# A change to a kernel

A Trainium2 kernel in raw Bass. Each change is traced through the code before it is run; then its result is given, and at the end why.

## The inputs

From the reference program:

~~~python
D_MODEL = 1024
BATCH = 1
SEQ = 512
DEPTH = 1
HEAD_DIM = 64
N_HEADS = D_MODEL // HEAD_DIM
MIX_WIDTH = N_HEADS * HEAD_DIM
N_HEADS_MOBA = N_HEADS // 4
N_HEADS_SB = N_HEADS // 4
N_HEADS_DIL = N_HEADS - N_HEADS_MOBA - N_HEADS_SB
MOBA_BLOCK = 256
MOBA_TOPK = 3
MOBA_QCHUNK = 32
SB_QBLOCK = 128
DIL_CONFIGS = ((128, 1), (512, 4), (2048, 16))
N_GROUPS = 4
EXPERTS_PER_GROUP = 4
MOE_TOPK = 2
D_EXPERT = D_MODEL // 4
NORM_EPS = 1e-6
NEG_INF = -1e30
kernel_name = "hymba_moba_stickbreak_dilated_hmoe"
_drawn_inputs = setup_inputs
def setup_inputs(seed: int = 0) -> dict:
    key = jax.random.key(seed)
    ks = jax.random.split(key, 16)
    f32 = jnp.float32
    D = D_MODEL
    def nrm(k, shape, scale):
        return jax.random.normal(k, shape, f32) * scale
    return {
        "x": nrm(ks[0], (BATCH, SEQ, D), 1.0),
        "ln1_g": 1.0 + nrm(ks[1], (DEPTH, D), 0.02),
        "w_in": nrm(ks[2], (DEPTH, D, 3 * MIX_WIDTH), D ** -0.5),
        "mix_norm_g": 1.0 + nrm(ks[3], (DEPTH, MIX_WIDTH), 0.02),
        "w_out": nrm(ks[4], (DEPTH, MIX_WIDTH, D), MIX_WIDTH ** -0.5),
        "ln2_g": 1.0 + nrm(ks[5], (DEPTH, D), 0.02),
        "w_group_router": nrm(ks[6], (DEPTH, D, N_GROUPS), D ** -0.5),
        "b_group_router": nrm(ks[7], (DEPTH, N_GROUPS), 0.01),
        "w_expert_router": nrm(ks[8], (DEPTH, N_GROUPS, D, EXPERTS_PER_GROUP), D ** -0.5),
        "b_expert_router": nrm(ks[9], (DEPTH, N_GROUPS, EXPERTS_PER_GROUP), 0.01),
        "w_gate": nrm(ks[10], (DEPTH, N_GROUPS, EXPERTS_PER_GROUP, D, D_EXPERT), D ** -0.5),
        "w_up": nrm(ks[11], (DEPTH, N_GROUPS, EXPERTS_PER_GROUP, D, D_EXPERT), D ** -0.5),
        "w_down": nrm(ks[12], (DEPTH, N_GROUPS, EXPERTS_PER_GROUP, D_EXPERT, D), D_EXPERT ** -0.5),
        "final_norm_g": 1.0 + nrm(ks[13], (D,), 0.02),
    }
def setup_inputs(seed=0):
    import zlib
    import numpy as np
    out = dict(_drawn_inputs(seed))
    spreads = {}
    factors = {'mix_norm_g': 3.708,
     'ln2_g': 3.196,
     'b_group_router': 8.0,
     'b_expert_router': 7.798,
     'final_norm_g': 2.746}
    for name, (base, spread) in spreads.items():
        noise = np.random.default_rng([zlib.crc32(name.encode()), seed]).standard_normal(out[name].shape)
        drawn = base * np.exp(spread * noise) if base else spread * noise
        out[name] = __import__('jax').numpy.asarray(drawn.astype(out[name].dtype))
    for name, factor in factors.items():
        out[name] = (out[name] * factor).astype(out[name].dtype)
    return out
~~~

## The kernel

This version passes the check below. Parts that the changes do not touch are left out, as marked.

~~~python
import concourse.bass as bass
from concourse import mybir
from contextlib import ExitStack
P = 128
SEQ, D = 512, 1024
HEADS, HD = 16, 64
TILES = SEQ // P
KC = D // P
PAIRS = HEADS // 2
SOFT_PAIRS = 6
GROUPS, PER_GROUP = 4, 4
EXPERTS = GROUPS * PER_GROUP
DE = D // 4
RC = DE // P
ROUTES = GROUPS + EXPERTS
TOPK = 2
SLOT_TURNS = SEQ // P
EPS = 1e-6
NEG = -1e30
UNITS = 2 * TILES
SETS = 4
EXPERT_TURNS = EXPERTS // SETS
WORDS = KC * 2 * DE + RC * D
COLS = SLOT_TURNS * EXPERTS
BIG = 1 << 20
SLOPES = [2.0 ** (-8.0 * (i + 1) / 4) for i in range(4)] + [2.0 ** (-8.0 * (i + 1) / 8) for i in range(8)]
MIX_GROUPS = [(0, 2), (2, 6), (6, 8)]
class Tally:
    def __init__(self, eng, sem):
        self.eng, self.sem, self.n, self.offset = eng, sem, 0, None
    def now(self):
        return self.n if self.offset is None else self.offset + self.n
    def mark(self, ins):
        ins.then_inc(self.sem, 1)
        self.n += 1
        return self.now()
    def wait(self, value=None):
        self.eng.wait_ge(self.sem, self.now() if value is None else value)
    def step(self, ins):
        self.mark(ins)
        self.wait()
    def enter(self, turn, per):
        self.first, self.per, self.offset = self.n, per, turn * per
    def leave(self, turns):
        assert self.n - self.first == self.per, (self.n - self.first, self.per)
        self.n, self.offset = self.first + turns * self.per, None
def decoder_layer(nc, x, gain1, w_qkv, gain_mix, w_out, gain2, w_route, b_route, w_expert, gain_final, out):
    F32, I32 = mybir.dt.float32, mybir.dt.int32
    U32 = mybir.dt.uint32
    ALU, ACT = mybir.AluOpType, mybir.ActivationFunctionType
    ctx = ExitStack()
    with ctx:
        def sb(name, shape, dt=F32):
            return ctx.enter_context(nc.sbuf_tensor(name, shape, dt))
        def sem(name):
            return ctx.enter_context(nc.semaphore(name))
        x_rows = sb("x_rows", [P, TILES, D])
        gain_row = sb("gain_row", [P, D])
        front = sb("front", [P, KC * SEQ + 3 * KC * P])
        hT = front[:, 0:KC * SEQ].rearrange("p (c t) -> p c t", c=KC)
        w_pair = front[:, KC * SEQ:].rearrange("p (s c m) -> p s c m", s=3, c=KC)
        set0, set1 = sb("set0", [P, WORDS]), sb("set1", [P, WORDS])
        mixer_w = sb("mixer_w", [P, PAIRS * D])
        wo = mixer_w[:, :].rearrange("p (c n) -> p c n", c=PAIRS)
        attn = sb("attn", [P, WORDS])
        sets = [set0[:, :], set1[:, :], mixer_w[:, 0:WORDS], attn[:, :]]
        o_all = sb("o_all", [P, PAIRS, SEQ])
        wide = sb("wide", [P, 2 * TILES * SEQ])
        at = [0]
        def part(region, words):
            at[0] += words
            return region[:, at[0] - words:at[0]]
# ... lines 73 to 80 left out
        SB_W = [SEQ - P * j for j in range(TILES)]
        SB_AT = [sum(SB_W[:j]) for j in range(TILES)]
        sb_n = sum(SB_W)
        soft = [wide[:, a * sb_n:(a + 1) * sb_n] for a in range(2)]
        stick = [wide[:, 2 * sb_n:3 * sb_n], attn[:, 0:sb_n]]
        h_rows = o_all[:, :, :].rearrange("p c t -> p (c t)").rearrange("p (t d) -> p t d", t=TILES)
        h2_rows = wide[:, :].rearrange("p (t d) -> p t d", t=TILES)
        h2T = front[:, 0:2 * D].rearrange("p (r c s) -> p r c s", r=2, c=KC)
        at[0] = 0
        x_slot = part(front, SETS * D).rearrange("p (r d) -> p r d", r=SETS)
        xT = part(front, 2 * D).rearrange("p (r c s) -> p r c s", r=2, c=KC)
        actT = part(front, 2 * DE).rearrange("p (r c s) -> p r c s", r=2, c=RC)
        assert at[0] <= KC * SEQ + 3 * KC * P
        y_slot = wide[:, :].rearrange("p (r d) -> p r d", r=SETS)
        o_flat = o_all[:, :, :].rearrange("p c t -> p (c t)")
        at[0] = 0
        act_t = part(o_flat, 4 * DE).rearrange("p (r f) -> p r f", r=4)
        slot_hot = part(o_flat, TOPK * TILES * P).rearrange("p (k t s) -> p k t s", k=TOPK, t=TILES)
        place_hot = part(o_flat, TOPK * TILES * COLS).rearrange("p (k t n) -> p k t n", k=TOPK, t=TILES)
        y_pairs = [set0[:, 0:2 * D], set0[:, 2 * D:4 * D], set1[:, 0:2 * D], set1[:, 2 * D:4 * D]]
        ident, ones = sb("ident", [P, P]), sb("ones", [P, P])
        neg_tri, neg_ones, before = sb("neg_tri", [P, P]), sb("neg_ones", [P, P]), sb("before", [P, P])
        slope = sb("slope", [P, 2 * SOFT_PAIRS])
# ... lines 104 to 135 left out
        dve_tick, pool_tick = sb("dve_tick", [1, UNITS]), sb("pool_tick", [1, 2 * SETS])
        fullest = sb("fullest", [1, 4])
        turns_i = sb("turns_i", [1, 2], I32)
        bank = [ctx.enter_context(nc.psum_tensor(f"bank{i}", [P, 512], F32)) for i in range(8)]
        S, T, O_BANK, PQ, PK, PV = bank[0:2], bank[2:4], bank[4], bank[5], bank[6], bank[7]
        h2_dram = nc.dram_tensor("h2_dram", [SEQ, D], F32).ap()
        y_dram = nc.dram_tensor("y_dram", [SEQ * TOPK, D], F32).ap()
        x_in, gain_in, small_in = [sem(f"x_in{t}") for t in range(TILES)], sem("gain_in"), sem("small_in")
        wqk_in, wv_in, wo_in = sem("wqk_in"), sem("wv_in"), sem("wo_in")
        expert_in = [sem(f"expert_in{b}") for b in range(SETS)]
        pool_own, act_own, dve_own, end_own, act_end = (sem(n) for n in ("pool_own", "act_own", "dve_own", "end_own", "act_end"))
        consts_ready, squares_done, gain1_used = sem("consts_ready"), sem("squares_done"), sem("gain1_used")
        iota_ready, count_ready, log_ready = sem("iota_ready"), sem("count_ready"), sem("log_ready")
        rows_ready, turned, hT_ready = sem("rows_ready"), sem("turned"), sem("hT_ready")
        q_done, k_done, v_done = sem("q_done"), sem("k_done"), sem("v_done")
        qk_ready, v_ready = sem("qk_ready"), sem("v_ready")
        score_done, biased, exp_done, normed = sem("score_done"), sem("biased"), sem("exp_done"), sem("normed")
        prob_turned, probT_ready, pv_done, o_ready = sem("prob_turned"), sem("probT_ready"), sem("pv_done"), sem("o_ready")
        z_done, abs_done, ln_done, soft_ready = sem("z_done"), sem("abs_done"), sem("ln_done"), sem("soft_ready")
# ... lines 155 to 170 left out
        def _(sp):
            for t in range(TILES):
                sp.dma_start(x_rows[:, t, :], x[t * P:(t + 1) * P, :]).then_inc(x_in[t], 16)
            sp.dma_start(gain_row[:, :], gain1.partition_broadcast(P)).then_inc(gain_in, 16)
            def load_qk(n):
                sp.dma_start(w_pair[:, 0:2, :, :], w_qkv[n, :, 0:2 * KC * P]
                             .rearrange("p (s c m) -> p s c m", s=2, c=KC)).then_inc(wqk_in, 16)
            def load_v(n):
                sp.dma_start(w_pair[:, 2, :, :], w_qkv[n, :, 2 * KC * P:3 * KC * P]
                             .rearrange("p (c m) -> p c m", c=KC)).then_inc(wv_in, 16)
            load_qk(0)
            load_v(0)
            sp.dma_start(gain_m[:, :], gain_mix).then_inc(small_in, 16)
            sp.dma_start(wr[:, :, :], w_route.rearrange("p (c n) -> p c n", c=KC)).then_inc(small_in, 16)
            sp.dma_start(br[:, :], b_route).then_inc(small_in, 16)
            sp.dma_start(wo, w_out.rearrange("p (c n) -> p c n", c=PAIRS)).then_inc(wo_in, 16)
            sp.wait_ge(rows_ready, TILES)
            sp.dma_start(gain_row[:, :], gain2.partition_broadcast(P)).then_inc(gain_in, 16)
            sp.wait_ge(k_done, 1)
            load_qk(1)
            sp.wait_ge(v_done, 1)
            load_v(1)
            for b in range(2):
                sp.dma_start(sets[b], w_expert[b]).then_inc(expert_in[b], 16)
            with sp.Fori(2, PAIRS) as n:
                sp.wait_ge(k_done, n)
                load_qk(n)
                sp.wait_ge(v_done, n)
                load_v(n)
            sp.wait_ge(mixed, TILES * 2)
            sp.dma_start(sets[2], w_expert[2]).then_inc(expert_in[2], 16)
            sp.dma_start(sets[3], w_expert[3]).then_inc(expert_in[3], 16)
            for t in range(TILES):
                sp.wait_ge(h2_ready, t + 1)
# ... lines 205 to 209 left out
            with sp.Fori(1, turns) as it:
                for b in range(SETS):
                    sp.wait_ge(y_done, it * (2 * SETS) + (2 * b + 2 - 2 * SETS))
                    sp.dma_start(sets[b], w_expert[(it % EXPERT_TURNS) * SETS + b, :, :]).then_inc(expert_in[b], 16)
            for b in range(SETS):
                sp.wait_ge(scattered[b], turns * 16)
            for t in range(TILES):
                sp.dma_start(y_pairs[t], y_dram[t * P * TOPK:(t + 1) * P * TOPK, :]
                             .rearrange("(p k) d -> p (k d)", k=TOPK)).then_inc(y_in[t], 16)
            for t in range(TILES):
                sp.wait_ge(out_ready, t + 1)
# ... lines 221 to 224 left out
        def _(pool):
            own = Tally(pool, pool_own)
            pool.memset(ident[:, :], 0.0).then_inc(pool_own, 1)
            pool.memset(neg_tri[:, :], -1.0).then_inc(pool_own, 1)
            pool.memset(before[:, :], 1.0).then_inc(pool_own, 1)
# ... lines 230 to 268 left out
            def gather(it, b):
                own.step(pool.tensor_copy(gather_at[:, b:b + 1], slot_of[:, bass.ds(it * SETS + b, 1)]))
                if not isinstance(it, int):
                    pool.tensor_tensor(pool_tick[:, b:b + 1], ones[0:1, 0:1], ones[0:1, 0:1], ALU.add)
                pool.indirect_dma_start(out=x_slot[:, b, :], out_offset=None, in_=h2_dram,
                                        in_offset=bass.IndirectOffsetOnAxis(ap=gather_at[:, b:b + 1].bitcast(U32), axis=0),
                                        bounds_check=last_token, oob_is_err=False).then_inc(gathered[b], 16)
            def scatter(it, b):
                pool.wait_ge(y0_copied, it * SETS + b + 1)
                pool.wait_ge(y1_copied, it * SETS + b + 1)
                own.step(pool.tensor_copy(scatter_at[:, b:b + 1], slot_to[:, bass.ds(it * SETS + b, 1)]))
                pool.tensor_tensor(pool_tick[:, SETS + b:SETS + b + 1], ones[0:1, 0:1], ones[0:1, 0:1], ALU.add)
                pool.indirect_dma_start(out=y_dram, out_offset=bass.IndirectOffsetOnAxis(ap=scatter_at[:, b:b + 1].bitcast(U32), axis=0),
                                        in_=y_slot[:, b, :], in_offset=None,
                                        bounds_check=last_row, oob_is_err=False).then_inc(scattered[b], 16)
# ... lines 284 to 292 left out
        def _(pe):
            pe.wait_ge(consts_ready, 1)
            pe.wait_ge(rows_ready, TILES)
            for c in range(KC):
                if c >= 2:
                    pe.wait_ge(hT_ready, c - 1)
                for t in range(TILES):
                    mm = pe.transpose(S[c % 2][:, t * P:(t + 1) * P], h_rows[:, t, c * P:(c + 1) * P], ident[:, :])
                mm.then_inc(turned, 1)
            def project_T(dst, s, done):
                for c in range(KC):
                    mm = pe.matmul(dst[:, :], w_pair[:, s, c, :], hT[:, c, :], start=(c == 0), stop=(c == KC - 1))
                mm.then_inc(done, 1)
            def project_v(n):
                pe.wait_ge(wv_in, n * 16 + 16)
                for t in range(TILES):
                    for c in range(KC):
                        mm = pe.matmul(PV[:, t * P:(t + 1) * P], hT[:, c, t * P:(t + 1) * P], w_pair[:, 2, c, :],
                                       start=(c == 0), stop=(c == KC - 1))
                mm.then_inc(v_done, 1)
            pe.wait_ge(hT_ready, KC)
            pe.wait_ge(wqk_in, 16)
            project_T(PQ, 0, q_done)
            project_T(PK, 1, k_done)
            def scores(n, u):
                a, i = divmod(u, TILES)
                w = (i + 1) * P
                if u >= 2:
                    pe.wait_ge(biased, n * UNITS + (u - 1))
                h = slice(a * HD, (a + 1) * HD)
                pe.matmul(S[u % 2][:, 0:w], qT[h, i * P:w], kT[h, 0:w], start=True, stop=True).then_inc(score_done, 1)
            def turn(n, u):
                a, i = divmod(u, TILES)
                pe.wait_ge(normed, n * UNITS + (u + 1))
                if u >= 2:
                    pe.wait_ge(probT_ready, n * UNITS + (u - 1))
                for j in range(i + 1):
                    mm = pe.transpose(T[u % 2][:, j * P:(j + 1) * P], prob[:, u % 4, j * P:(j + 1) * P], ident[:, :])
                mm.then_inc(prob_turned, 1)
            def values(n, a, src, ready):
                ready()
                pe.wait_ge(v_ready, n + 1)
                if a == 0:
                    pe.wait_ge(o_ready, n + 1)
                for j in range(TILES):
                    mm = pe.matmul(O_BANK[a * HD:(a + 1) * HD, j * P:SEQ], v_tok[:, j, a * HD:(a + 1) * HD], src(j),
                                   start=(j == 0), stop=(j == TILES - 1), skip_group_check=True)
                mm.then_inc(pv_done, 1)
            with pe.Fori(0, SOFT_PAIRS) as n:
                pe.wait_ge(qk_ready, 2 * n + 2)
                for u in range(UNITS):
                    scores(n, u)
                    if u == 1:
                        project_v(n)
                    if u >= 2:
                        turn(n, u - 2)
                    if u == 6:
                        values(n, 0, lambda j: probT[:, 0, j, j * P:SEQ],
                               lambda: pe.wait_ge(probT_ready, n * UNITS + TILES))
                pe.wait_ge(wqk_in, 16 * n + 32)
                project_T(PQ, 0, q_done)
                turn(n, UNITS - 2)
                project_T(PK, 1, k_done)
                turn(n, UNITS - 1)
                values(n, 1, lambda j: probT[:, 1, j, j * P:SEQ],
                       lambda: pe.wait_ge(probT_ready, n * UNITS + UNITS))
            Z = bank[0:4]
            def stick_z(n, a):
                g = 2 * (n - SOFT_PAIRS) + a
                h = slice(a * HD, (a + 1) * HD)
                for j in reversed(range(TILES)):
                    if g >= 1:
                        pe.wait_ge(stick_exp, (g - 1) * TILES + TILES - j)
                    pe.matmul(Z[j][:, 0:SB_W[j]], kT[h, j * P:(j + 1) * P], qT[h, j * P:SEQ], start=True, stop=False,
                              skip_group_check=True).then_inc(z_done, 1)
            def stick_tail(n, a):
                g = 2 * (n - SOFT_PAIRS) + a
                for j in reversed(range(TILES)):
                    pe.wait_ge(soft_ready, g * TILES + TILES - j)
                    for jj in reversed(range(j, TILES)):
                        mm = pe.matmul(Z[j][:, (jj - j) * P:SB_W[j]], (neg_tri if jj == j else neg_ones)[:, :],
                                       soft[a][:, SB_AT[jj]:SB_AT[jj] + SB_W[jj]], start=False, stop=(jj == j),
                                       skip_group_check=True)
                    mm.then_inc(stick_sum, 1)
            for n in range(SOFT_PAIRS, PAIRS):
                g = 2 * (n - SOFT_PAIRS)
                pe.wait_ge(qk_ready, 2 * n + 2)
                stick_z(n, 0)
                project_v(n)
                stick_tail(n, 0)
                stick_z(n, 1)
                if n + 1 < PAIRS:
                    pe.wait_ge(wqk_in, 16 * (n + 2))
                    project_T(PQ, 0, q_done)
                    project_T(PK, 1, k_done)
                for a in range(2):
                    if a == 1:
                        stick_tail(n, 1)
# ... lines 391 to 397 left out
            def turn_h2(t):
                pe.wait_ge(h2_ready, t + 1)
                for c in range(KC):
                    if c % 4 == 0 and t:
                        pe.wait_ge(h2T_ready, 2 * t - 1 + c // 4)
                    mm = pe.transpose(S[c // 4][:, (c % 4) * P:(c % 4 + 1) * P], h2_rows[:, t, c * P:(c + 1) * P], ident[:, :])
                    if c % 4 == 3:
                        mm.then_inc(turned2, 1)
            def route(t):
                o = bank[2][:, t * ROUTES:(t + 1) * ROUTES]
                pe.matmul(o, ones[0:1, :], br[:, :], start=True, stop=False)
                for c in range(KC):
                    if c % 4 == 0:
                        pe.wait_ge(h2T_ready, 2 * t + 1 + c // 4)
                    mm = pe.matmul(o, h2T[:, t % 2, c, :], wr[:, c, :], start=False, stop=(c == KC - 1))
                mm.then_inc(routed, 1)
            pe.wait_ge(wo_in, 16)
            pe.wait_ge(small_in, 48)
            pe.wait_ge(y_ready, PAIRS)
            for t in range(TILES):
                for half in range(2):
# ... lines 419 to 446 left out
            XT, GU, AT, Y = bank[0:2], bank[2:4], bank[4], bank[5:7]
            def turn_rows(it, b):
                pe.wait_ge(gathered[b], it * 16 + 16)
                for c in range(KC):
                    if c % 4 == 0 and not (isinstance(it, int) and it + b == 0):
                        pe.wait_ge(xT_ready, it * (2 * SETS) + 2 * b - 1 + c // 4)
                    mm = pe.transpose(XT[c // 4][:, (c % 4) * P:(c % 4 + 1) * P], x_slot[:, b, c * P:(c + 1) * P], ident[:, :])
                mm.then_inc(xT_done, 1)
            def gate_up(it, b, half):
                w = sets[b][:, 0:KC * 2 * DE].rearrange("p (c f) -> p c f", c=KC)
                if half == 0:
                    pe.wait_ge(expert_in[b], it * 16 + 16)
                    if not (isinstance(it, int) and b < 2):
                        pe.wait_ge(act_ready, it * SETS + b - 1)
                pe.wait_ge(xT_ready, it * (2 * SETS) + 2 * b + half + 1)
                for c in range(half * 4, half * 4 + 4):
                    mm = pe.matmul(GU[b % 2][:, :], xT[:, b % 2, c, :], w[:, c, :], start=(c == 0), stop=(c == KC - 1))
                if half:
                    mm.then_inc(gu_done, 1)
            def turn_act(it, b):
                pe.wait_ge(act_ready, it * SETS + b + 1)
                for c in range(RC):
                    mm = pe.transpose(AT[:, c * P:(c + 1) * P], act_t[:, 3, c * P:(c + 1) * P], ident[:, :])
                mm.then_inc(actT_done, 1)
            def down(it, b):
                w = sets[b][:, KC * 2 * DE:].rearrange("p (c d) -> p c d", c=RC)
                pe.wait_ge(actT_ready, it * SETS + b + 1)
                for half in range(2):
                    if not (isinstance(it, int) and it * SETS + b == 0):
                        pe.wait_ge((y0_copied, y1_copied)[half], it * SETS + b)
                    for c in range(RC):
                        mm = pe.matmul(Y[half][:, :], actT[:, b % 2, c, :], w[:, c, half * 512:(half + 1) * 512],
                                       start=(c == 0), stop=(c == RC - 1))
                    mm.then_inc(y_done, 1)
            def expert_step(it, b, first=False):
                before = (it, b - 1) if b else (it - 1, SETS - 1)
                gate_up(it, b, 0)
                if not first:
                    turn_act(*before)
                gate_up(it, b, 1)
                turn_rows(*((it, b + 1) if b + 1 < SETS else (it + 1, 0)))
                if not first:
                    down(*before)
# ... lines 490 to 501 left out
        def _(act):
            own = Tally(act, act_own)
            act.preload_act_table_set("natural_log_exp_and_others")
            def root(v, r, wait, done):
                wait()
                own.step(act.activation(r, v, ACT.Ln))
                act.activation(r, r, ACT.Exp, scale=-0.5).then_inc(done, 1)
            for t in range(TILES):
                act.wait_ge(x_in[t], 16)
                act.activation(h_rows[:, t, :], x_rows[:, t, :], ACT.Square, accum_out=ss[:, t:t + 1]).then_inc(squares_done, 1)
            root(var[:, :], rs[:, :], lambda: act.wait_ge(root_in, 1), root_ready)
            for c in range(KC):
                act.wait_ge(turned, c + 1)
                act.activation(hT[:, c, :], S[c % 2][:, :], ACT.Copy).then_inc(hT_ready, 1)
            act.wait_ge(count_ready, 1)
            act.activation(log_count[:, 1, :], count, ACT.Ln).then_inc(count_ready, 1)
            def evac_q(n):
                act.wait_ge(q_done, n + 1)
                act.activation(qT, PQ[:, :], ACT.Copy, scale=HD ** -0.5).then_inc(qk_ready, 1)
            def evac_k(n):
                act.wait_ge(k_done, n + 1)
                act.activation(kT, PK[:, :], ACT.Copy).then_inc(qk_ready, 1)
            evac_q(0)
            evac_k(0)
            def exponent(n, u):
                a, i = divmod(u, TILES)
                w = (i + 1) * P
                act.wait_ge(biased, n * UNITS + (u + 1))
                act.activation(prob[:, u % 4, 0:w], prob[:, u % 4, 0:w], ACT.Exp, bias=neg_max[:, u:u + 1], scale=-1.0,
                               accum_out=den[:, u:u + 1]).then_inc(exp_done, 1)
            def store_T(n, u):
                a, i = divmod(u, TILES)
                act.wait_ge(prob_turned, n * UNITS + (u + 1))
                act.activation(probT[:, a, 0:i + 1, i * P:(i + 1) * P],
                               T[u % 2][:, 0:(i + 1) * P].rearrange("p (j q) -> p j q", q=P), ACT.Copy).then_inc(probT_ready, 1)
            with act.Fori(0, SOFT_PAIRS) as n:
                for u in range(UNITS):
                    exponent(n, u)
                    if u >= 2:
                        store_T(n, u - 2)
                evac_q(n + 1)
                store_T(n, UNITS - 2)
                evac_k(n + 1)
                store_T(n, UNITS - 1)
            for n in range(SOFT_PAIRS, PAIRS):
                for a in range(2):
# ... lines 548 to 557 left out
                        cols = stick[a][:, SB_AT[j]:SB_AT[j] + SB_W[j]]
                        act.wait_ge(stick_sum, g * TILES + TILES - j)
                        act.activation(cols, bank[j][:, 0:SB_W[j]], ACT.Exp).then_inc(stick_exp, 1)
                    if a == 1 and n + 1 < PAIRS:
                        evac_q(n + 1)
                        evac_k(n + 1)
            for n in range(PAIRS):
                act.wait_ge(o_ready, n + 2)
                if n == 0:
                    act.wait_ge(pv_done, 2 * PAIRS)
                act.activation(probT[:, n // TILES, n % TILES, :], o_all[:, n, :], ACT.Square).then_inc(sq_ready, 1)
            for g in range(3):
                root((kT, qT, bias[:, 0, :])[g], prob[:, g, :],
                     lambda g=g: act.wait_ge(root_in, 2 + g), root_ready)
            def evac_h2T(t):
                for half in range(2):
                    act.wait_ge(turned2, 2 * t + half + 1)
                    act.activation(h2T[:, t % 2, 4 * half:4 * half + 4, :],
                                   bank[half][:, :].rearrange("p (c s) -> p c s", c=4), ACT.Copy).then_inc(h2T_ready, 1)
            for t in range(TILES):
                act.wait_ge(x1_ready, 2 * t + 2)
# ... lines 579 to 592 left out
            def evac_xT(it, b):
                act.wait_ge(xT_done, it * SETS + b + 1)
                for half in range(2):
                    act.activation(xT[:, b % 2, 4 * half:4 * half + 4, :],
                                   bank[half][:, :].rearrange("p (c s) -> p c s", c=4), ACT.Copy).then_inc(xT_ready, 1)
            def silu_exp(it, b):
                act.wait_ge(gu_done, it * SETS + b + 1)
                if not (isinstance(it, int) and it * SETS + b == 0):
                    act.wait_ge(act_ready, it * SETS + b)
                act.activation(act_t[:, 0, :], bank[2 + b % 2][:, 0:DE], ACT.Exp, scale=-1.0).then_inc(sig_ready, 1)
            def evac_actT(it, b):
                act.wait_ge(actT_done, it * SETS + b + 1)
                act.activation(actT[:, b % 2, :, :], bank[4][:, 0:DE].rearrange("p (c s) -> p c s", c=RC),
                               ACT.Copy).then_inc(actT_ready, 1)
            def evac_y0(it, b):
                act.wait_ge(y_done, it * (2 * SETS) + 2 * b + 1)
                if not isinstance(it, int):
                    act.wait_ge(scattered[b], it * 16)
                act.activation(y_slot[:, b, 0:512], bank[5][:, :], ACT.Copy).then_inc(y0_copied, 1)
            def expert_step(it, b, first=False):
                before = (it, b - 1) if b else (it - 1, SETS - 1)
                if not first:
                    evac_actT(*before)
                silu_exp(it, b)
                evac_xT(*((it, b + 1) if b + 1 < SETS else (it + 1, 0)))
                if not first:
                    evac_y0(*before)
# ... lines 620 to 628 left out
            for t in range(TILES):
                act.wait_ge(x2_ready, TOPK * (t + 1))
                act.activation(h2_rows[:, t, :], x_rows[:, t, :], ACT.Square, accum_out=ss[:, t:t + 1]).then_inc(sq2_done, 1)
                root(var[:, t:t + 1], rs[:, t:t + 1], lambda: act.wait_ge(root_in, 9 + t), root_ready)
        @block.vector
        def _(dve):
            own = Tally(dve, dve_own)
            roots = [0]
            def variance(v, total, n):
                dve.tensor_scalar(v, total, 1.0 / n, EPS, ALU.mult, ALU.add).then_inc(root_in, 1)
            def refine(v, r, tmp):
                roots[0] += 1
                dve.wait_ge(root_ready, roots[0])
                own.step(dve.tensor_tensor(tmp, r, r, ALU.mult))
                own.step(dve.tensor_tensor(tmp, tmp, v, ALU.mult))
                own.step(dve.tensor_scalar(tmp, tmp, -0.5, 1.5, ALU.mult, ALU.add))
                own.step(dve.tensor_tensor(r, r, tmp, ALU.mult))
# ... lines 646 to 650 left out
            for t in range(TILES):
                dve.scalar_tensor_tensor(out=h_rows[:, t, :], in0=x_rows[:, t, :], scalar=rs[:, t:t + 1], in1=gain_row[:, :],
                                         op0=ALU.mult, op1=ALU.mult).then_inc(rows_ready, 1)
            dve.wait_ge(iota_ready, 4 + len(SLOPES))
            own.step(dve.tensor_scalar(count, neg_dist, float(-P), None, ALU.is_ge))
            for dilation in (4, 16):
                own.step(dve.tensor_scalar(mod_i, dist_i, dilation - 1, None, ALU.bitwise_and))
                own.step(dve.scalar_tensor_tensor(out=count, in0=mod_i, scalar=0.0, in1=count, op0=ALU.is_equal, op1=ALU.add))
            own.step(dve.tensor_scalar(hits, count, 0.0, NEG, ALU.is_equal, ALU.mult))
            dve.tensor_scalar(count, count, 1.0, None, ALU.max).then_inc(count_ready, 1)
            dve.wait_ge(count_ready, 2)
            dve.tensor_tensor(log_count[:, 1, :], log_count[:, 1, :], hits, ALU.add).then_inc(log_ready, 1)
            dve.wait_ge(log_ready, 3)
            dve.sem_inc(o_ready, 1)
            def evac_v(n):
                dve.wait_ge(v_done, n + 1)
                dve.tensor_copy(v_tok[:, :, :], PV[:, :].rearrange("p (j d) -> p j d", j=TILES)).then_inc(v_ready, 1)
            def bias_scores(n, u):
                a, i = divmod(u, TILES)
                w = (i + 1) * P
                dve.wait_ge(score_done, n * UNITS + (u + 1))
                dve.memset(dve_tick[:, u:u + 1], 0.0)
                dve.tensor_tensor_reduce(out=prob[:, u % 4, 0:w], in0=S[u % 2][:, 0:w], in1=bias[:, a, SEQ - w:SEQ],
                                         scale=-1.0, scalar=3e38, op0=ALU.add, op1=ALU.min,
                                         accum_out=neg_max[:, u:u + 1]).then_inc(biased, 1)
            def normalise(n, u):
                a, i = divmod(u, TILES)
                w = (i + 1) * P
                dve.wait_ge(exp_done, n * UNITS + (u + 1))
                own.step(dve.reciprocal(rden[:, u:u + 1], den[:, u:u + 1]))
                dve.tensor_scalar(prob[:, u % 4, 0:w], prob[:, u % 4, 0:w], rden[:, u:u + 1], None, ALU.mult).then_inc(normed, 1)
            def evac_o(n):
                dve.wait_ge(pv_done, 2 * n + 2)
                if isinstance(n, int):
                    dst = o_all[:, n, :]
                else:
                    dst = o_all[:, bass.ds(n, 1), :].rearrange("p a t -> p (a t)")
                dve.tensor_copy(dst, O_BANK[:, :]).then_inc(o_ready, 1)
            with dve.Fori(0, SOFT_PAIRS) as n:
                own.enter(n, 2 + UNITS)
# ... lines 691 to 696 left out
                for u in range(UNITS):
                    bias_scores(n, u)
                    if u == 2:
                        evac_v(n)
                    if u >= 1:
                        normalise(n, u - 1)
                normalise(n, UNITS - 1)
                evac_o(n)
            own.leave(SOFT_PAIRS)
            for n in range(SOFT_PAIRS, PAIRS):
                for a in range(2):
# ... lines 708 to 713 left out
                        diag = soft[a][:, SB_AT[j]:SB_AT[j] + P]
                        dve.tensor_tensor(diag, diag, before[:, :], ALU.mult).then_inc(soft_ready, 1)
                    if a == 0:
                        evac_v(n)
                evac_o(n)
            dve.wait_ge(small_in, 48)
            for g, (lo, hi) in enumerate(MIX_GROUPS):
                v = (kT, qT, bias[:, 0, :])[g]
# ... lines 722 to 740 left out
            def best(lo):
                for t in range(lo, lo + TILES):
                    own.mark(dve.max(out=top[:, t, :], in_=pad[:, t, :]))
                own.wait()
                for t in range(lo, lo + TILES):
                    own.mark(dve.max_index(out=top_i[:, t, :], in_max=top[:, t, :], in_values=pad[:, t, :]))
                own.wait()
                own.step(dve.tensor_copy(idx_f[:, lo:lo + TILES, :], top_i[:, lo:lo + TILES, 0:2]))
# ... lines 749 to 816 left out
            def swiglu(it, b):
                gu = bank[2 + b % 2]
                dve.wait_ge(sig_ready, it * SETS + b + 1)
                own.step(dve.tensor_scalar(act_t[:, 1, :], act_t[:, 0, :], 1.0, None, ALU.add))
                own.step(dve.reciprocal(act_t[:, 1, :], act_t[:, 1, :]))
                own.step(dve.tensor_tensor(act_t[:, 2, :], gu[:, 0:DE], act_t[:, 1, :], ALU.mult))
                dve.tensor_tensor(act_t[:, 3, :], gu[:, DE:2 * DE], act_t[:, 2, :], ALU.mult).then_inc(act_ready, 1)
            def evac_y1(it, b):
                dve.wait_ge(y_done, it * (2 * SETS) + 2 * b + 2)
                if not isinstance(it, int):
                    dve.wait_ge(scattered[b], it * 16)
                dve.tensor_copy(y_slot[:, b, 512:1024], bank[6][:, :]).then_inc(y1_copied, 1)
            def expert_step(it, b, first=False):
                swiglu(it, b)
                if not first:
                    evac_y1(*((it, b - 1) if b else (it - 1, SETS - 1)))
# ... lines 833 to 857 left out
def kernel(x, ln1_g, w_in, mix_norm_g, w_out, ln2_g, w_group_router, b_group_router, w_expert_router,
# ... lines 859 to 883 left out
    args = [nc.dram_tensor(n, a.shape, mybir.dt.float32, kind="ExternalInput").ap() for n, a in arrays.items()]
    out = nc.dram_tensor("out", (SEQ, D), mybir.dt.float32, kind="ExternalOutput").ap()
# ... lines 886 to 889 left out
~~~

## The check

Each version is built for the chip and then run in the instruction-level simulator with its race detector on. The run must end, and the outputs must be finite and agree with the reference within bounds. A version can fail by a data race, a semaphore race, a deadlock, NaN or inf, wrong values, a read of memory that it has not written, or a refusal by the build. The simulator fills memory that was never written with NaN and refuses most reads of bytes that still belong to an earlier tile.

## Change 1, to the kernel above

~~~diff
--- before.py
+++ after.py
@@ -56,14 +56,10 @@
             return ctx.enter_context(nc.semaphore(name))
         x_rows = sb("x_rows", [P, TILES, D])
         gain_row = sb("gain_row", [P, D])
-        front = sb("front", [P, KC * SEQ + 3 * KC * P])
-        hT = front[:, 0:KC * SEQ].rearrange("p (c t) -> p c t", c=KC)
-        w_pair = front[:, KC * SEQ:].rearrange("p (s c m) -> p s c m", s=3, c=KC)
-        set0, set1 = sb("set0", [P, WORDS]), sb("set1", [P, WORDS])
+        set0 = sb("set0", [P, WORDS])
         mixer_w = sb("mixer_w", [P, PAIRS * D])
         wo = mixer_w[:, :].rearrange("p (c n) -> p c n", c=PAIRS)
         attn = sb("attn", [P, WORDS])
-        sets = [set0[:, :], set1[:, :], mixer_w[:, 0:WORDS], attn[:, :]]
         o_all = sb("o_all", [P, PAIRS, SEQ])
         wide = sb("wide", [P, 2 * TILES * SEQ])
         at = [0]
@@ -81,23 +77,11 @@
         SB_W = [SEQ - P * j for j in range(TILES)]
         SB_AT = [sum(SB_W[:j]) for j in range(TILES)]
         sb_n = sum(SB_W)
+        vT = sb("vT", [P, SEQ])
         soft = [wide[:, a * sb_n:(a + 1) * sb_n] for a in range(2)]
         stick = [wide[:, 2 * sb_n:3 * sb_n], attn[:, 0:sb_n]]
         h_rows = o_all[:, :, :].rearrange("p c t -> p (c t)").rearrange("p (t d) -> p t d", t=TILES)
         h2_rows = wide[:, :].rearrange("p (t d) -> p t d", t=TILES)
-        h2T = front[:, 0:2 * D].rearrange("p (r c s) -> p r c s", r=2, c=KC)
-        at[0] = 0
-        x_slot = part(front, SETS * D).rearrange("p (r d) -> p r d", r=SETS)
-        xT = part(front, 2 * D).rearrange("p (r c s) -> p r c s", r=2, c=KC)
-        actT = part(front, 2 * DE).rearrange("p (r c s) -> p r c s", r=2, c=RC)
-        assert at[0] <= KC * SEQ + 3 * KC * P
-        y_slot = wide[:, :].rearrange("p (r d) -> p r d", r=SETS)
-        o_flat = o_all[:, :, :].rearrange("p c t -> p (c t)")
-        at[0] = 0
-        act_t = part(o_flat, 4 * DE).rearrange("p (r f) -> p r f", r=4)
-        slot_hot = part(o_flat, TOPK * TILES * P).rearrange("p (k t s) -> p k t s", k=TOPK, t=TILES)
-        place_hot = part(o_flat, TOPK * TILES * COLS).rearrange("p (k t n) -> p k t n", k=TOPK, t=TILES)
-        y_pairs = [set0[:, 0:2 * D], set0[:, 2 * D:4 * D], set1[:, 0:2 * D], set1[:, 2 * D:4 * D]]
         ident, ones = sb("ident", [P, P]), sb("ones", [P, P])
         neg_tri, neg_ones, before = sb("neg_tri", [P, P]), sb("neg_ones", [P, P]), sb("before", [P, P])
         slope = sb("slope", [P, 2 * SOFT_PAIRS])
@@ -136,19 +120,47 @@
         dve_tick, pool_tick = sb("dve_tick", [1, UNITS]), sb("pool_tick", [1, 2 * SETS])
         fullest = sb("fullest", [1, 4])
         turns_i = sb("turns_i", [1, 2], I32)
+        with ExitStack() as projecting:
+            def split(name, shape):
+                return [projecting.enter_context(nc.sbuf_tensor(f"{name}_{part}", shape, mybir.dt.float32r))
+                        for part in ("high", "low")]
+            hT = split("hT", [P, KC, SEQ])
+            w_even, w_odd = split("w_even", [P, KC, P]), split("w_odd", [P, KC, P])
+            w_raw = projecting.enter_context(nc.sbuf_tensor("w_raw", [P, 2, KC, P], F32))
+        w_split = [w_even, w_odd, w_even]
+        w_whole = [w_raw[:, 0, :, :], w_raw[:, 1, :, :], w_raw[:, 0, :, :]]
+        front = sb("front", [P, KC * SEQ + 3 * KC * P])
+        set1 = sb("set1", [P, WORDS])
+        sets = [set0[:, :], set1[:, :], mixer_w[:, 0:WORDS], attn[:, :]]
+        h2T = front[:, 0:2 * D].rearrange("p (r c s) -> p r c s", r=2, c=KC)
+        at[0] = 0
+        x_slot = part(front, SETS * D).rearrange("p (r d) -> p r d", r=SETS)
+        xT = part(front, 2 * D).rearrange("p (r c s) -> p r c s", r=2, c=KC)
+        actT = part(front, 2 * DE).rearrange("p (r c s) -> p r c s", r=2, c=RC)
+        assert at[0] <= KC * SEQ + 3 * KC * P
+        y_slot = wide[:, :].rearrange("p (r d) -> p r d", r=SETS)
+        o_flat = o_all[:, :, :].rearrange("p c t -> p (c t)")
+        at[0] = 0
+        act_t = part(o_flat, 4 * DE).rearrange("p (r f) -> p r f", r=4)
+        slot_hot = part(o_flat, TOPK * TILES * P).rearrange("p (k t s) -> p k t s", k=TOPK, t=TILES)
+        place_hot = part(o_flat, TOPK * TILES * COLS).rearrange("p (k t n) -> p k t n", k=TOPK, t=TILES)
+        y_pairs = [set0[:, 0:2 * D], set0[:, 2 * D:4 * D], set1[:, 0:2 * D], set1[:, 2 * D:4 * D]]
         bank = [ctx.enter_context(nc.psum_tensor(f"bank{i}", [P, 512], F32)) for i in range(8)]
         S, T, O_BANK, PQ, PK, PV = bank[0:2], bank[2:4], bank[4], bank[5], bank[6], bank[7]
         h2_dram = nc.dram_tensor("h2_dram", [SEQ, D], F32).ap()
         y_dram = nc.dram_tensor("y_dram", [SEQ * TOPK, D], F32).ap()
         x_in, gain_in, small_in = [sem(f"x_in{t}") for t in range(TILES)], sem("gain_in"), sem("small_in")
-        wqk_in, wv_in, wo_in = sem("wqk_in"), sem("wv_in"), sem("wo_in")
+        w_in = [sem(n) for n in ("wq_in", "wk_in", "wv_in")]
+        w_high = [sem(n) for n in ("wq_high", "wk_high", "wv_high")]
+        w_low = [sem(n) for n in ("wq_low", "wk_low", "wv_low")]
+        wo_in, hT_high = sem("wo_in"), sem("hT_high")
         expert_in = [sem(f"expert_in{b}") for b in range(SETS)]
         pool_own, act_own, dve_own, end_own, act_end = (sem(n) for n in ("pool_own", "act_own", "dve_own", "end_own", "act_end"))
         consts_ready, squares_done, gain1_used = sem("consts_ready"), sem("squares_done"), sem("gain1_used")
         iota_ready, count_ready, log_ready = sem("iota_ready"), sem("count_ready"), sem("log_ready")
         rows_ready, turned, hT_ready = sem("rows_ready"), sem("turned"), sem("hT_ready")
         q_done, k_done, v_done = sem("q_done"), sem("k_done"), sem("v_done")
-        qk_ready, v_ready = sem("qk_ready"), sem("v_ready")
+        qk_ready, vT_ready, v_turned, v_ready = sem("qk_ready"), sem("vT_ready"), sem("v_turned"), sem("v_ready")
         score_done, biased, exp_done, normed = sem("score_done"), sem("biased"), sem("exp_done"), sem("normed")
         prob_turned, probT_ready, pv_done, o_ready = sem("prob_turned"), sem("probT_ready"), sem("pv_done"), sem("o_ready")
         z_done, abs_done, ln_done, soft_ready = sem("z_done"), sem("abs_done"), sem("ln_done"), sem("soft_ready")
@@ -172,31 +184,29 @@
             for t in range(TILES):
                 sp.dma_start(x_rows[:, t, :], x[t * P:(t + 1) * P, :]).then_inc(x_in[t], 16)
             sp.dma_start(gain_row[:, :], gain1.partition_broadcast(P)).then_inc(gain_in, 16)
-            def load_qk(n):
-                sp.dma_start(w_pair[:, 0:2, :, :], w_qkv[n, :, 0:2 * KC * P]
-                             .rearrange("p (s c m) -> p s c m", s=2, c=KC)).then_inc(wqk_in, 16)
-            def load_v(n):
-                sp.dma_start(w_pair[:, 2, :, :], w_qkv[n, :, 2 * KC * P:3 * KC * P]
-                             .rearrange("p (c m) -> p c m", c=KC)).then_inc(wv_in, 16)
-            load_qk(0)
-            load_v(0)
+            def load_w(n, w):
+                sp.dma_start(w_whole[w], w_qkv[n, :, w * KC * P:(w + 1) * KC * P]
+                             .rearrange("p (c m) -> p c m", c=KC)).then_inc(w_in[w], 16)
+            load_w(0, 0)
+            load_w(0, 1)
+            sp.wait_ge(w_low[0], 1)
+            load_w(0, 2)
             sp.dma_start(gain_m[:, :], gain_mix).then_inc(small_in, 16)
             sp.dma_start(wr[:, :, :], w_route.rearrange("p (c n) -> p c n", c=KC)).then_inc(small_in, 16)
             sp.dma_start(br[:, :], b_route).then_inc(small_in, 16)
             sp.dma_start(wo, w_out.rearrange("p (c n) -> p c n", c=PAIRS)).then_inc(wo_in, 16)
+            sp.dma_start(sets[0], w_expert[0]).then_inc(expert_in[0], 16)
             sp.wait_ge(rows_ready, TILES)
             sp.dma_start(gain_row[:, :], gain2.partition_broadcast(P)).then_inc(gain_in, 16)
-            sp.wait_ge(k_done, 1)
-            load_qk(1)
-            sp.wait_ge(v_done, 1)
-            load_v(1)
-            for b in range(2):
-                sp.dma_start(sets[b], w_expert[b]).then_inc(expert_in[b], 16)
-            with sp.Fori(2, PAIRS) as n:
-                sp.wait_ge(k_done, n)
-                load_qk(n)
-                sp.wait_ge(v_done, n)
-                load_v(n)
+            with sp.Fori(1, PAIRS) as n:
+                sp.wait_ge(w_low[2], n)
+                load_w(n, 0)
+                sp.wait_ge(w_low[1], n)
+                load_w(n, 1)
+                sp.wait_ge(w_low[0], n + 1)
+                load_w(n, 2)
+            sp.wait_ge(v_done, PAIRS)
+            sp.dma_start(sets[1], w_expert[1]).then_inc(expert_in[1], 16)
             sp.wait_ge(mixed, TILES * 2)
             sp.dma_start(sets[2], w_expert[2]).then_inc(expert_in[2], 16)
             sp.dma_start(sets[3], w_expert[3]).then_inc(expert_in[3], 16)
@@ -299,21 +309,22 @@
                 for t in range(TILES):
                     mm = pe.transpose(S[c % 2][:, t * P:(t + 1) * P], h_rows[:, t, c * P:(c + 1) * P], ident[:, :])
                 mm.then_inc(turned, 1)
-            def project_T(dst, s, done):
+            def project(n, w, dst, done):
+                pe.wait_ge(w_low[w], n + 1)
+                terms = ((0, 0), (1, 0), (0, 1))
                 for c in range(KC):
-                    mm = pe.matmul(dst[:, :], w_pair[:, s, c, :], hT[:, c, :], start=(c == 0), stop=(c == KC - 1))
+                    for k, (of_w, of_h) in enumerate(terms):
+                        mm = pe.matmul(dst[:, :], w_split[w][of_w][:, c, :], hT[of_h][:, c, :],
+                                       start=(c + k == 0), stop=(c == KC - 1 and k == 2))
                 mm.then_inc(done, 1)
-            def project_v(n):
-                pe.wait_ge(wv_in, n * 16 + 16)
-                for t in range(TILES):
-                    for c in range(KC):
-                        mm = pe.matmul(PV[:, t * P:(t + 1) * P], hT[:, c, t * P:(t + 1) * P], w_pair[:, 2, c, :],
-                                       start=(c == 0), stop=(c == KC - 1))
-                mm.then_inc(v_done, 1)
+            def turn_v(n):
+                pe.wait_ge(vT_ready, n + 1)
+                for j in range(TILES):
+                    mm = pe.transpose(PV[:, j * P:(j + 1) * P], vT[:, j * P:(j + 1) * P], ident[:, :])
+                mm.then_inc(v_turned, 1)
             pe.wait_ge(hT_ready, KC)
-            pe.wait_ge(wqk_in, 16)
-            project_T(PQ, 0, q_done)
-            project_T(PK, 1, k_done)
+            project(0, 0, PQ, q_done)
+            project(0, 1, PK, k_done)
             def scores(n, u):
                 a, i = divmod(u, TILES)
                 w = (i + 1) * P
@@ -343,16 +354,17 @@
                 for u in range(UNITS):
                     scores(n, u)
                     if u == 1:
-                        project_v(n)
+                        project(n, 2, PV, v_done)
+                    if u == 3:
+                        turn_v(n)
                     if u >= 2:
                         turn(n, u - 2)
                     if u == 6:
                         values(n, 0, lambda j: probT[:, 0, j, j * P:SEQ],
                                lambda: pe.wait_ge(probT_ready, n * UNITS + TILES))
-                pe.wait_ge(wqk_in, 16 * n + 32)
-                project_T(PQ, 0, q_done)
+                project(n + 1, 0, PQ, q_done)
                 turn(n, UNITS - 2)
-                project_T(PK, 1, k_done)
+                project(n + 1, 1, PK, k_done)
                 turn(n, UNITS - 1)
                 values(n, 1, lambda j: probT[:, 1, j, j * P:SEQ],
                        lambda: pe.wait_ge(probT_ready, n * UNITS + UNITS))
@@ -378,13 +390,13 @@
                 g = 2 * (n - SOFT_PAIRS)
                 pe.wait_ge(qk_ready, 2 * n + 2)
                 stick_z(n, 0)
-                project_v(n)
+                project(n, 2, PV, v_done)
                 stick_tail(n, 0)
+                turn_v(n)
                 stick_z(n, 1)
                 if n + 1 < PAIRS:
-                    pe.wait_ge(wqk_in, 16 * (n + 2))
-                    project_T(PQ, 0, q_done)
-                    project_T(PK, 1, k_done)
+                    project(n + 1, 0, PQ, q_done)
+                    project(n + 1, 1, PK, k_done)
                 for a in range(2):
                     if a == 1:
                         stick_tail(n, 1)
@@ -510,9 +522,18 @@
                 act.wait_ge(x_in[t], 16)
                 act.activation(h_rows[:, t, :], x_rows[:, t, :], ACT.Square, accum_out=ss[:, t:t + 1]).then_inc(squares_done, 1)
             root(var[:, :], rs[:, :], lambda: act.wait_ge(root_in, 1), root_ready)
+            def split_high(n, w):
+                act.wait_ge(w_in[w], n * 16 + 16)
+                if w == 2:
+                    act.wait_ge(q_done, n + 1)
+                elif not isinstance(n, int) or n:
+                    act.wait_ge((v_done, k_done)[w], n)
+                act.activation(w_split[w][0][:, :, :], w_whole[w], ACT.Copy).then_inc(w_high[w], 1)
+            split_high(0, 0)
+            split_high(0, 1)
             for c in range(KC):
                 act.wait_ge(turned, c + 1)
-                act.activation(hT[:, c, :], S[c % 2][:, :], ACT.Copy).then_inc(hT_ready, 1)
+                act.activation(hT[0][:, c, :], S[c % 2][:, :], ACT.Copy).then_inc(hT_high, 1)
             act.wait_ge(count_ready, 1)
             act.activation(log_count[:, 1, :], count, ACT.Ln).then_inc(count_ready, 1)
             def evac_q(n):
@@ -522,6 +543,7 @@
                 act.wait_ge(k_done, n + 1)
                 act.activation(kT, PK[:, :], ACT.Copy).then_inc(qk_ready, 1)
             evac_q(0)
+            split_high(0, 2)
             evac_k(0)
             def exponent(n, u):
                 a, i = divmod(u, TILES)
@@ -539,7 +561,10 @@
                     exponent(n, u)
                     if u >= 2:
                         store_T(n, u - 2)
+                    if u in (4, 5):
+                        split_high(n + 1, u - 4)
                 evac_q(n + 1)
+                split_high(n + 1, 2)
                 store_T(n, UNITS - 2)
                 evac_k(n + 1)
                 store_T(n, UNITS - 1)
@@ -558,8 +583,12 @@
                         cols = stick[a][:, SB_AT[j]:SB_AT[j] + SB_W[j]]
                         act.wait_ge(stick_sum, g * TILES + TILES - j)
                         act.activation(cols, bank[j][:, 0:SB_W[j]], ACT.Exp).then_inc(stick_exp, 1)
+                    if a == 0 and n + 1 < PAIRS:
+                        split_high(n + 1, 0)
+                        split_high(n + 1, 1)
                     if a == 1 and n + 1 < PAIRS:
                         evac_q(n + 1)
+                        split_high(n + 1, 2)
                         evac_k(n + 1)
             for n in range(PAIRS):
                 act.wait_ge(o_ready, n + 2)
@@ -651,6 +680,16 @@
             for t in range(TILES):
                 dve.scalar_tensor_tensor(out=h_rows[:, t, :], in0=x_rows[:, t, :], scalar=rs[:, t:t + 1], in1=gain_row[:, :],
                                          op0=ALU.mult, op1=ALU.mult).then_inc(rows_ready, 1)
+            def split_low(n, w):
+                high, low = w_split[w]
+                dve.wait_ge(w_high[w], n + 1)
+                dve.tensor_tensor(low[:, :, :], w_whole[w], high[:, :, :].bitcast(F32), ALU.subtract).then_inc(w_low[w], 1)
+            split_low(0, 0)
+            split_low(0, 1)
+            for c in range(KC):
+                dve.wait_ge(hT_high, c + 1)
+                dve.tensor_tensor(hT[1][:, c, :], S[c % 2][:, :], hT[0][:, c, :].bitcast(F32), ALU.subtract).then_inc(hT_ready, 1)
+            split_low(0, 2)
             dve.wait_ge(iota_ready, 4 + len(SLOPES))
             own.step(dve.tensor_scalar(count, neg_dist, float(-P), None, ALU.is_ge))
             for dilation in (4, 16):
@@ -662,8 +701,11 @@
             dve.tensor_tensor(log_count[:, 1, :], log_count[:, 1, :], hits, ALU.add).then_inc(log_ready, 1)
             dve.wait_ge(log_ready, 3)
             dve.sem_inc(o_ready, 1)
+            def evac_vT(n):
+                dve.wait_ge(v_done, n + 1)
+                dve.tensor_copy(vT[:, :], PV[:, :]).then_inc(vT_ready, 1)
             def evac_v(n):
-                dve.wait_ge(v_done, n + 1)
+                dve.wait_ge(v_turned, n + 1)
                 dve.tensor_copy(v_tok[:, :, :], PV[:, :].rearrange("p (j d) -> p j d", j=TILES)).then_inc(v_ready, 1)
             def bias_scores(n, u):
                 a, i = divmod(u, TILES)
@@ -697,10 +739,15 @@
                 for u in range(UNITS):
                     bias_scores(n, u)
                     if u == 2:
+                        evac_vT(n)
+                    if u == 4:
                         evac_v(n)
                     if u >= 1:
                         normalise(n, u - 1)
+                    if u in (5, 6):
+                        split_low(n + 1, u - 5)
                 normalise(n, UNITS - 1)
+                split_low(n + 1, 2)
                 evac_o(n)
             own.leave(SOFT_PAIRS)
             for n in range(SOFT_PAIRS, PAIRS):
@@ -714,7 +761,13 @@
                         diag = soft[a][:, SB_AT[j]:SB_AT[j] + P]
                         dve.tensor_tensor(diag, diag, before[:, :], ALU.mult).then_inc(soft_ready, 1)
                     if a == 0:
+                        evac_vT(n)
                         evac_v(n)
+                        if n + 1 < PAIRS:
+                            split_low(n + 1, 0)
+                            split_low(n + 1, 1)
+                if n + 1 < PAIRS:
+                    split_low(n + 1, 2)
                 evac_o(n)
             dve.wait_ge(small_in, 48)
             for g, (lo, hi) in enumerate(MIX_GROUPS):
~~~

### Trace

1. The diff, hunk by hunk.
 - Allocation: `front` and `set1` move after a closed `projecting` stack that holds float32r `hT`, `w_even`, `w_odd` (high and low each) and F32 `w_raw`. `vT` is new, and `sets`, `h2T`, `x_slot`, `y_pairs` and others move with `front`.
 - Semaphores: `wqk_in`/`wv_in` become `w_in[3]`. New are `w_high[3]`, `w_low[3]`, `hT_high`, `vT_ready`, `v_turned`.
 - SP: `load_w(n, w)` per weight; `sets[0]` loads early, `sets[1]` after `v_done >= PAIRS`.
 - PE: `project` runs three float32r products per chunk; V is projected transposed into `PV`, then `turn_v` transposes `vT` back into `PV`.
 - ACT: `split_high`, and the evacuation of hT into `hT[0]` with `hT_high`.
 - DVE: `split_low`, the low part of hT with `hT_ready`, and `evac_vT` before `evac_v`.

2. Space. The projecting set is hT 2 x 16384, w_even 8192, w_odd 8192, w_raw 8192, together 57344 bytes per partition. `front` (28672) plus `set1` (24576) is 53248 and reuses those bytes. Peak growth is 4096 plus 2048 for `vT`. The other allocations are partly left out, so the total cannot be formed.

3. Does `set1` overwrite live operands? Under stack allocation it covers bytes 28672 to 53248 of the region: part of low hT, w_even, w_odd and half of w_raw. Its load follows `sp.wait_ge(v_done, PAIRS)`. The eighth increment is on `project(7, 2)`, the last projection; PE matmuls complete in program order per the Trainium skill's TensorE page, and that projection waited `w_low[2] >= 8`, which follows the last split's reads of `w_raw`. The overlap is closed. `sets[0]` goes into `set0`, which no printed projection buffer aliases.

4. Operand legality. `tensor_tensor` in `split_low` has two SBUF inputs, both from partition 0, so no quadrant mismatch. The hT subtraction has one PSUM input, `S[c % 2]`, and one SBUF input, which the PSUM page allows. Both matmul operands are float32r with 512 moving columns, one bank, fp32 output. Three terms high*high, low*high, high*low keep the product near fp32. The value question closes.

5. hT trips. At c=0 PE fills S[0], `turned`=1; ACT writes `hT[0][:, 0]`, `hT_high`=1; DVE waits `hT_high >= 1`, reads S[0], `hT_ready`=1. At c=2 PE waits `hT_ready >= 1` before rewriting S[0], so both readers have finished. At c=7 it waits `hT_ready >= 6`, chunk 5, the previous user of S[1]. ACT on one bank and DVE on the other do not collide.

6. SP's first trips. `load_w(0, 0)` fills raw slot 0, `load_w(0, 1)` slot 1, then `sp.wait_ge(w_low[0], 1)` guards slot 0 before `load_w(0, 2)`. DVE reaches `split_low(0, 0)` after the `h_rows` products; gain1 and the x tiles were issued earlier on SP, so the printed lines give no cycle there.

7. First trips of the splits. ACT runs `split_high(0, 0)` at `w_in[0] >= 16`, giving `w_high[0]`=1, and `split_high(0, 1)`, giving `w_high[1]`=1. DVE's two splits bring `w_low[0]` and `w_low[1]` to 1. After the eight hT chunks `hT_ready` is 8, and PE runs `project(0, 0)` and `project(0, 1)`: `q_done`=1, `k_done`=1.

8. Question: who issues the third split, and behind what? DVE's next instruction after the hT loop is `split_low(0, 2)`, whose first line is `dve.wait_ge(w_high[2], n + 1)`, a wait for `w_high[2] >= 1`. The only printed producer is `split_high(0, 2)` on ACT.

9. ACT's order after the hT loop is `act.wait_ge(count_ready, 1)`, the `Ln` of `count` which adds one to `count_ready`, `evac_q(0)`, then `split_high(0, 2)`. So the producer of `w_high[2]` stands behind a wait for `count_ready >= 1`.

10. Who makes `count_ready` one? The increment is `dve.tensor_scalar(count, count, 1.0, None, ALU.max).then_inc(count_ready, 1)`, and on DVE that line lies below `split_low(0, 2)`, after the iota wait and the dilation loop. The other printed increment is ACT's own `Ln`, behind its own wait. Could a left-out line add one? DVE then waits `count_ready >= 2`, which is exactly its own increment plus ACT's; a third incrementer would let that wait pass before the `Ln`. The passing code therefore counts two.

11. The cycle is: DVE waits for `w_high[2]` from ACT; ACT waits for `count_ready` from DVE. Both queues are in order (strict FIFO for ScalarE and VectorE, the PSUM page of the Trainium skill states), and each wait stands in its own stream ahead of the needed increment. In the old code DVE went from `rows_ready` directly to the count computation with no wait on a later ACT instruction, so this edge is new.

12. Is there a timing that avoids it? Neither wait has an alternative value source, so no schedule does. `q_done` reaching 1 does not help, because ACT never gets to `evac_q(0)`. PE then issues score 0 only after `qk_ready >= 2`, which is never reached; SP stops at `w_low[2] >= 1` in its Fori.

13. Remaining places, briefly. In the loop, ACT's `split_high(n + 1, 0)` at u=4 waits `v_done >= n + 1`, the V projection issued at u=1, and DVE's matching `split_low` at u=5 comes later; no crossing there. `split_high(n + 1, 2)` follows `evac_q(n + 1)`, and DVE's partner follows `normalise(n, UNITS - 1)`, whose exponent precedes it on ACT. `project(n + 1, 0)` sits before `turn(n, 6)` but needs only the u=5 split. PV is rewritten by `turn_v(n)` only after `vT_ready >= n + 1`, when its first contents have been copied out. In the stick part, `evac_vT` and `evac_v` follow the a=0 soft blocks, and PE's `stick_tail(n, 0)` precedes `turn_v(n)`, which agrees with the DVE order.

14. Weighing. The space total and the builder's treatment of handles used after `projecting` closes are unverified; the space total could only give a refusal at build. The ACT/DVE cycle at startup is certain on every schedule and precedes any output. The forecast is a deadlock: DVE should stall at `split_low(0, 2)` on `w_high[2]`, with ACT on `count_ready`.

Verdict before the run: it deadlocks (chance of passing: 4 in 100).

### Result

The version deadlocked.

~~~text
DeadlockException: Deadlock detected!
simulate(): machine quiescent with 24 timeline(s) still parked — deadlock:
  core 0 I-1487: parked on SemWait { wait: SyncWait { sync_type: semaphore, id: 130, ant_name: Some("count_ready"), wait_mode: sem_ge_imm, wait_value: Some(1), wait_reg: None }, receive_overhead_ns: 8 }
  core 0 I-2023: parked on SemWait { wait: SyncWait { sync_type: semaphore, id: 111, ant_name: Some("wv_high"), wait_mode: sem_ge_imm, wait_value: Some(1), wait_reg: None }, receive_overhead_ns: 7 }
  core 0 I-225: parked on SemWait { wait: SyncWait { sync_type: semaphore, id: 131, ant_name: Some("log_ready"), wait_mode: sem_ge_imm, wait_value: Some(1), wait_reg: None }, receive_overhead_ns: 8 }
[cut]
~~~

## Trying a fix

Step 11 found it. I-1487, parked on `count_ready` for 1, is ACT; I-2023, parked on `wv_high` for 1, is DVE in `split_low(0, 2)`. The cut message lists other waiters. The repair must let DVE increment `count_ready` before it waits for the V split.

~~~diff
--- before.py
+++ after.py
@@ -690,5 +690,4 @@
                 dve.wait_ge(hT_high, c + 1)
                 dve.tensor_tensor(hT[1][:, c, :], S[c % 2][:, :], hT[0][:, c, :].bitcast(F32), ALU.subtract).then_inc(hT_ready, 1)
-            split_low(0, 2)
             dve.wait_ge(iota_ready, 4 + len(SLOPES))
             own.step(dve.tensor_scalar(count, neg_dist, float(-P), None, ALU.is_ge))
@@ -702,4 +701,5 @@
             dve.wait_ge(log_ready, 3)
             dve.sem_inc(o_ready, 1)
+            split_low(0, 2)
             def evac_vT(n):
                 dve.wait_ge(v_done, n + 1)
~~~

DVE now gives `count_ready` its first count, ACT runs `Ln`, `evac_q(0)` and `split_high(0, 2)`, and DVE makes the low part before its loop, where PE first needs `w_low[2]`. No count or byte changes. The later splits, both raw slots and `PV` trace in order. What remains is a fault the deadlock hid: float32r accuracy, or a left-out line that touches the moved regions. That risk is moderate. Chance of passing: 82 in 100.

The patched version passed the check.

The pass confirms that the startup cycle is gone and that the later splits, raw slots and PV order satisfy the simulator; the patched version was not run on a chip. It cures the fault and keeps the whole change. The call stands lower than the cycle needs: below the `count_ready` increment would do, while here the third low split also waits for `count_ready` >= 2 and `log_ready` >= 3, which the cure does not need. The try's "must" is too strong: ACT could instead issue `split_high(0, 2)` before `act.wait_ge(count_ready, 1)`, since its waits, for `w_in[2]` and `q_done`, need nothing from below that line; this order was not run.

## Why change 1 failed

The rule, from the code: an in-order stream must not wait for an increment that another stream issues only behind a wait which nothing but a later line of the first can satisfy, directly or through further streams. Before the change, DVE went from the `h_rows` products to the `count` lines without waiting for a later ACT instruction. The PSUM page of the Trainium skill gives the ScalarE and VectorE queues as strict FIFO, so a chip would likely hang too; that was not run.

The trace in hindsight. The verdict was right, and steps 8 to 11 decided it.

Step 8 is false in "The only printed producer is `split_high(0, 2)`": `split_high(n + 1, 2)` also raises `w_high[2]`, in the soft loop and in the stick part. Those calls stand later on ACT, so the cycle holds.

Step 10 inferred from the wait for 2 that no left-out line raises `count_ready`; the result bears this out. Step 13's stick order rests partly on left-out soft lines, and the patched version clears it in the simulator. The space total and the handles used after `projecting` closes, left open in steps 2 and 14, caused no build refusal: the failing version reached simulation.

To carry over. When a change makes one in-order engine wait for another's new result, list what the producer waits for ahead of it, and check that none of those waits depends, directly or through another engine, on an increment that only a line below the new wait on the consumer's own stream can give.
